# A change to a kernel

A Trainium2 kernel in raw Bass. Each change is traced through the code before it is run; then its result is given, and at the end why.

## The inputs

From the reference program:

~~~python
D_MODEL = 1024
BATCH = 1
SEQ = 256
DEPTH = 1
N_MEM = 256
MEM_HEADS = 4
MEM_HEAD_DIM = 128
MEM_WIDTH = MEM_HEADS * MEM_HEAD_DIM
GDN_HEADS = 4
GDN_HEAD_DIM = 128
GDN_WIDTH = GDN_HEADS * GDN_HEAD_DIM
GDN_CONV = 4
GDN_CHUNK = 64
CONV_WIDTH = 512
SHORT_CONV = 3
N_BRANCH = 3
N_EXPERTS = 32
TOP_K = 4
D_FF_EXPERT = 1024
SWIGLU_LIMIT = 7.0
SWIGLU_ALPHA = 1.702
MOE_BLOCK = 256
LN_EPS = 1e-5
RMS_EPS = 1e-6
DEEPNORM_ALPHA = (2 * DEPTH) ** 0.25
DEEPNORM_BETA = (8 * DEPTH) ** -0.25
IN_SPLIT_SIZES = (3 * GDN_WIDTH, GDN_HEADS, GDN_HEADS, GDN_WIDTH,
                  CONV_WIDTH, CONV_WIDTH, CONV_WIDTH, MEM_WIDTH, N_BRANCH * D_MODEL)
D_IN_PROJ = 3 * GDN_WIDTH + 2 * GDN_HEADS + GDN_WIDTH + 3 * CONV_WIDTH + MEM_WIDTH + N_BRANCH * D_MODEL
kernel_name = 'hybrid_gdn_shortconv_memxattn_moe_deepnorm'
_drawn_inputs = setup_inputs
def setup_inputs(seed: int = 0) -> dict:
    key = jax.random.key(seed)
    ks = jax.random.split(key, 24)
    f32 = jnp.float32
    L = DEPTH
    def nrm(k, shape, scale):
        return jax.random.normal(k, shape, f32) * scale
    dt = jnp.exp(jax.random.uniform(ks[7], (L, GDN_HEADS), f32, float(np.log(1e-3)), float(np.log(1e-1))))
    return {
        'x': nrm(ks[0], (BATCH, SEQ, D_MODEL), 1.0),
        'mem': nrm(ks[1], (BATCH, N_MEM, D_MODEL), 1.0),
        'ln0_g': 1.0 + nrm(ks[2], (D_MODEL,), 0.02),
        'ln0_b': nrm(ks[3], (D_MODEL,), 0.02),
        'w_in': nrm(ks[4], (L, D_MODEL, D_IN_PROJ), D_MODEL ** -0.5),
        'conv_qkv': nrm(ks[5], (L, GDN_CONV, 3 * GDN_WIDTH), GDN_CONV ** -0.5),
        'conv_mix': nrm(ks[6], (L, SHORT_CONV, CONV_WIDTH), SHORT_CONV ** -0.5),
        'a_log': jnp.log(jax.random.uniform(ks[8], (L, GDN_HEADS), f32, 1.0, 16.0)),
        'dt_bias': dt + jnp.log(-jnp.expm1(-dt)),
        'gdn_norm': 1.0 + nrm(ks[9], (L, GDN_HEAD_DIM), 0.02),
        'w_mem_kv': nrm(ks[10], (L, D_MODEL, 2 * MEM_WIDTH), D_MODEL ** -0.5),
        'w_br': nrm(ks[11], (L, N_BRANCH, GDN_WIDTH, D_MODEL), GDN_WIDTH ** -0.5),
        'w_o': nrm(ks[12], (L, D_MODEL, D_MODEL), DEEPNORM_BETA * D_MODEL ** -0.5),
        'ln1_g': 1.0 + nrm(ks[13], (L, D_MODEL), 0.02),
        'ln1_b': nrm(ks[14], (L, D_MODEL), 0.02),
        'w_router': nrm(ks[15], (L, D_MODEL, N_EXPERTS), D_MODEL ** -0.5),
        'b_router': nrm(ks[16], (L, N_EXPERTS), 0.01),
        'w_gate_up': nrm(ks[17], (L, N_EXPERTS, D_MODEL, 2 * D_FF_EXPERT), D_MODEL ** -0.5),
        'b_gate_up': nrm(ks[18], (L, N_EXPERTS, 2 * D_FF_EXPERT), 0.01),
        'w_down': nrm(ks[19], (L, N_EXPERTS, D_FF_EXPERT, D_MODEL), DEEPNORM_BETA * D_FF_EXPERT ** -0.5),
        'b_down': nrm(ks[20], (L, N_EXPERTS, D_MODEL), 0.01),
        'ln2_g': 1.0 + nrm(ks[21], (L, D_MODEL), 0.02),
        'ln2_b': nrm(ks[22], (L, D_MODEL), 0.02),
    }
def setup_inputs(seed=0):
    import zlib
    import numpy as np
    out = dict(_drawn_inputs(seed))
    spreads = {}
    factors = {'gdn_norm': 4.293,
     'b_router': 2.933,
     'b_gate_up': 8.0,
     'b_down': 8.0,
     'ln2_g': 2.751,
     'ln2_b': 2.828}
    for name, (base, spread) in spreads.items():
        noise = np.random.default_rng([zlib.crc32(name.encode()), seed]).standard_normal(out[name].shape)
        drawn = base * np.exp(spread * noise) if base else spread * noise
        out[name] = __import__('jax').numpy.asarray(drawn.astype(out[name].dtype))
    for name, factor in factors.items():
        out[name] = (out[name] * factor).astype(out[name].dtype)
    return out
~~~

## The kernel

This version passes the check below. Parts that the changes do not touch are left out, as marked.

~~~python
from contextlib import ExitStack
import concourse.bass as bass
from concourse import mybir
F32 = mybir.dt.float32
F32R = mybir.dt.float32r
I32 = mybir.dt.int32
U32 = mybir.dt.uint32
BF16 = mybir.dt.bfloat16
ALU = mybir.AluOpType
ACT = mybir.ActivationFunctionType
AX = mybir.AxisListType
P = 128
D = 1024
T = 256
NT = T // P
KD = D // P
H = 4
DH = 128
W = H * DH
NMEM = 256
CHUNK = 64
NPB = NT * H
# ... lines 23 to 29 left out
SLOT = 4096
RAW = 3
PIECE = SLOT // 4
SPLITS = 3
# ... lines 34 to 40 left out
RMS_EPS = 1e-6
ALPHA = 2 ** 0.25
LIMIT = 7.0
SWIGLU_ALPHA = 1.702
NOT_HERE = 1000.0
BIG = 1e30
C_QKV, C_AB = 0, 3 * W
C_Z = C_AB + 2 * H
C_XC, C_GB, C_GC, C_QM = C_Z + W, C_Z + 2 * W, C_Z + 3 * W, C_Z + 4 * W
C_GL = C_Z + 5 * W
# ... lines 51 to 63 stand in the diff
    + ["olen", "onorm"]
)
def mixer_schedule():
    order = [("memT", 0), ("prep", 0), ("memT", 1), ("prep", 1), ("memT", 2), ("memT", 3)]
    order += [("ln stats", t) for t in range(NT)] + [("prep", 2), ("prep", 3)] + [("ln root", t) for t in range(NT)]
# ... lines 69 to 87 stand in the diff
        order += [attention.pop(0)]
        order += [("g", s) for s in g[:2 if len(g) > KD - n else 1]]
        g = g[2 if len(g) > KD - n else 1:]
    assert not g and not attention
    for b in (2, 1, 0):
        order += [("gate", b, n) for n in range(KD)] if b < 2 else []
        for n in range(KD):
            order += [("br", b, n)]
            if b == 0:
                order += [("sum hi", n)] + ([("sum", n - 1)] if n else [])
            if b == 2:
                order += {0: [("g", "olen")], 3: [("g", "onorm")]}.get(n, [])
        order += [("sum", KD - 1)] if b == 0 else []
        order += [("ya", 0)] if b == 2 else []
    order += [("wo", 0, t) for t in range(NT)]
    order += [("wo", 1, 0), ("ln", 1, 0), ("wo", 1, 1), ("ln", 1, 1), ("x1T", 0, 0), ("x1T", 0, 1)]
    order += [("x1T", 1, 0), ("x1T", 1, 1), ("logits", 0), ("logits", 1)]
    order += [("rank", 0)]
# ... lines 106 to 108 left out
    for s in order:
# ... lines 110 to 127 left out
def hybrid_layer(nc, x, mem, ln0_g, ln0_b, w_in, conv_qkv, conv_mix, a_log, dt_bias, gdn_norm,
                 w_mem_kv, w_br, w_o, ln1_g, ln1_b, w_router, b_router, w_gate_up, b_gate_up,
                 w_down, b_down, ln2_g, ln2_b, out):
    with ExitStack() as ctx:
        def sb(name, shape, dt=F32, scope=ctx):
            return scope.enter_context(nc.sbuf_tensor(name, shape, dt))
        def sem(name):
            return ctx.enter_context(nc.semaphore(name))
# ... lines 136 to 138 left out
        ROW_B, N_ROWS = ROW_G + KD, ROW_G + 2 * KD
        ps = [ctx.enter_context(nc.psum_tensor(f"bank{n}", [P, 512], F32)) for n in range(8)]
        class Space:
            def __init__(self, tensor, size):
                self.tensor, self.size, self.used = tensor, size, 0
            def at(self, start, *shape):
# ... lines 145 to 152 left out
            def new(self, *shape):
                a, n = self.at(self.used, *shape), 1
                for k in shape:
                    n *= k
                self.used += n
                return a
        hx = sb("hx", [P, NT, D])
        raw01 = sb("raw", [P, 2, SLOT])
        ident = sb("ident", [P, P])
        ones = sb("ones", [P, P])
        before = sb("before", [P, P])
# ... lines 164 to 167 left out
        tiny = Space(sb("tiny", [P, 172]), 172)
        ln_stats = [[tiny.new(6) for _ in range(2)] for _ in range(NT)]
        ln_mv, ln_std, ln_rstd = tiny.new(NT, 2), tiny.new(NT), tiny.new(NT)
        eps_ln, eps_rms = tiny.new(1), tiny.new(1)
        pre_g, beta = tiny.new(NT, H), tiny.new(NT, H)
        gb_o = tiny.used
        t_a, t_b, t_c = tiny.new(NT, H), tiny.new(NT, H), tiny.new(NT, H)
        gb_cols = tiny.at(gb_o, 2, KD)
# ... lines 176 to 186 stand in the diff
        raw = [raw01[:, 0, :], raw01[:, 1, :], e.new(SLOT)]
        R = 1024
        o_pad = e.used; e.new(3 * R)
        squares = e.at(o_pad, 2 * H, T)
        T1, LTs = e.at(o_pad, NPB, CHUNK), [e.at(o_pad + R, NPB, CHUNK), e.at(o_pad + 2 * R, NPB, CHUNK)]
        nq, o_tok = e.at(o_pad, H, 2 * T), e.at(o_pad + 2 * R, NT, W)
        o_qkv = e.used; qkvT = e.new(12, T)
        qT, kT, vT = qkvT[:, 0:H, :], qkvT[:, H:2 * H, :], qkvT[:, 2 * H:3 * H, :]
        u_tok = e.at(o_qkv + R, NT, W)
        kbe, vbeta = e.at(o_qkv + R, NPB, P), e.at(o_qkv + 2 * R, NPB, P)
        o_eb = e.used; expg = e.new(NPB, P)
        state, vnew = e.at(o_eb, H, DH), e.at(o_eb + W, H, DH)
        LT = e.new(NPB, P)
        blocks = e.at(e.used, LEVELS + 1, P)
        kend = e.new(NPB, P)
        zs, qm, kmT = e.new(H, T), e.new(H, T), e.new(H, NMEM)
        assert e.used >= 4 * SLOT
        vm = e.new(NT, W)
        decayT_o = e.used; decayT = e.new(NPB, P)
        yaT = e.at(decayT_o, H, T)
        o_gb = e.used; gb, xc = e.new(H, T), e.new(H, T)
        first_gates = e.at(o_gb, KD, T)
# ... lines 209 to 224 left out
        block_upper, block_ones, negmask = (sb(n, [P, P], scope=early) for n in ("block_upper", "block_ones", "negmask"))
# ... lines 226 to 280 left out
        h_turned, h_split = sem("h_turned"), sem("h_split")
# ... lines 282 to 290 left out
        bank_free = [sem(f"bank_free{n}") for n in range(BANKS)]
        bank_hi = sem("bank_hi")
        x1_added = sem("x1_added")
        consts, pads = sem("consts"), sem("pads")
        cols_turned, cols_ready = sem("cols_turned"), sem("cols_ready")
        pool_chain, dve_chain, act_chain = sem("pool_chain"), sem("dve_chain"), sem("act_chain")
        ln_var, ln_root, ln_done = sem("ln_var"), sem("ln_root"), sem("ln_done")
# ... lines 298 to 304 stand in the diff
        ya_ready, ya_hi, ya_split = sem("ya_ready"), sem("ya_hi"), sem("ya_split")
        sum_ready, sum_hi = sem("sum_ready"), sem("sum_hi")
        r_max, r_exp, r_mask, r_sel, r_cols, r_items, r_turned = (sem(n) for n in (
            "r_max", "r_exp", "r_mask", "r_sel", "r_cols", "r_items", "r_turned"))
        moe_consts = sem("moe_consts")
        onehots, gathered, tokens_in = sem("onehots"), sem("gathered"), sem("tokens_in")
        rows_copied, x_turned, tokens_cut = sem("rows_copied"), sem("x_turned"), sem("tokens_cut")
# ... lines 312 to 342 left out
        def piece_views(q):
            n, j = q // 4, q % 4
            kind = MIXER_SLOTS[n][0]
            flat, hi, lo = raw[n % RAW], w_hi[:, q % SPLITS, :], w_lo[:, q % SPLITS, :]
            if kind == "br":
                k, src = H, flat.rearrange("p (k n) -> p k n", k=H)[:, :, 2 * P * j:2 * P * (j + 1)]
            elif kind in ("kv", "wo"):
                k, src = 2, flat.rearrange("p (k n) -> p k n", k=KD)[:, 2 * j:2 * j + 2, :]
            else:
                k, src = KD, flat.rearrange("p (k n) -> p k n", k=KD)[:, :, P * j:P * (j + 1)]
            return src, hi.rearrange("p (k n) -> p k n", k=k), lo.rearrange("p (k n) -> p k n", k=k)
        def as_f32(a):
            return a.bitcast(F32)
        GP, GD, GA = {}, {}, {}
        gp = gd = ga = 0
# ... lines 358 to 366 stand in the diff
        CHUNK_ROWS = [slice(CHUNK * n, CHUNK * (n + 1)) for n in range(P // CHUNK)]
        def act_gdn(act, name):
            a = nc.scalar
            if name == "decay":
                act.wait_ge(g_dve, GD["decay"])
                for n in range(2):
                    a.activation(expg[:, H * n:H * n + H, :].rearrange("p a b -> p (a b)"), ps[4 + n][:, :], ACT.Exp)
                a.activation(bexp, gcum, ACT.Exp).then_inc(g_act, 1)
                a.activation(kend_s, kend_s, ACT.Exp).then_inc(g_act, 1)
# ... lines 376 to 386 stand in the diff
                for p in range(NPB):
                    ins = a.activation(kend[:, p, :], ps[4 + p // 4][:, (p % 4) * P:(p % 4 + 1) * P], ACT.Copy,
                                       scale=kend_s[:, p // H, p % H:p % H + 1])
                ins.then_inc(g_act, 1)
            elif name.startswith("lx") and name != "lx0":
                act.wait_ge(g_pe, GP[name])
                a.copy(T1.rearrange("p a b -> p (a b)"), ps[4][:, :]).then_inc(g_act, 1)
            elif name == "kcum":
                act.wait_ge(g_pe, GP[name])
                for s, rows in enumerate(CHUNK_ROWS):
                    a.mul(nq_tiles[:, :, :, 3 * CHUNK * s:3 * CHUNK * s + CHUNK],
                          ps[4 + s][:, :].rearrange("p (t h n) -> p t h n", t=NT, h=H), -1.0)
                a.copy(nq_tiles[:, :, :, CHUNK:3 * CHUNK], qT.rearrange("p h (t n) -> p t h n", t=NT)).then_inc(g_act, 1)
            elif name.startswith("state"):
                c = int(name[5:])
                rows = CHUNK_ROWS[1 - c % 2]
                act.wait_ge(g_pe, GP[name])
# ... lines 404 to 410 stand in the diff
            mm, tr = nc.tensor.matmul, nc.tensor.transpose
            def out4(n):
                return ps[4 + n // 4][:, (n % 4) * P:(n % 4 + 1) * P]
            def spread(a, t, n):
                return a[:, t, n:n + 1].broadcast_to([P, P])
            def out_c(b, rows, p):
# ... lines 417 to 449 stand in the diff
                for p in range(NPB):
                    for rows in CHUNK_ROWS:
                        ins = mm(out_c(6, rows, p), chunk_T(kT, p)[:, rows], chunk_T(qT, p)[:, rows], start=True, stop=True)
            elif name == "tokens":
                pe.wait_ge(g_dve, GD["scores"])
                for p in range(NPB):
                    tr(out4(p), chunk_T(kT, p), ident[:])
                for p in range(NPB):
                    ins = tr(out4(NPB + p), chunk_T(vT, p), ident[:])
            elif name.startswith("lx"):
                n = int(name[2:])
                pe.wait_ge(g_pool, n + 1)
                pe.wait_ge(g_dve, GD["tokens"] if n == 0 else GD["lx0"] if n == 1 else GD[f"xlx{n - 1}"])
                pe.wait_ge(g_act, GA["tokens"])
                for p in range(NPB):
                    for rows in CHUNK_ROWS:
                        ins = mm(out_c(4, rows, p), LTs[n % 2][rows, p, :], ident[rows, rows] if n == 0 else X[rows, p, :],
                                 start=True, stop=True)
            elif name.startswith("xlx"):
                n = int(name[3:])
                pe.wait_ge(g_act, GA[f"lx{n}"])
                for p in range(NPB):
                    for rows in CHUNK_ROWS:
                        ins = mm(out_c(4, rows, p), T1[rows, p, :], XT[rows, p, :], start=True, stop=True)
                if n < LEVELS - 1:
                    for p in range(NPB):
                        for rows in CHUNK_ROWS:
                            ins = mm(out_c(6, rows, p), XT[rows, p, :], T1[rows, p, :], start=True, stop=True)
            elif name == "kcum":
                pe.wait_ge(g_dve, GD[f"xlx{LEVELS - 1}"])
                for p in range(NPB):
                    for s, rows in enumerate(CHUNK_ROWS):
                        mm(out_c(4 + s, slice(0, P), p), kbe[rows, p, :], XT[rows, p, :], start=True, stop=True)
                for p in range(NPB):
# ... lines 484 to 486 left out
            elif name == "vnew0":
                return
            elif name.startswith("vnew"):
                c = int(name[4:])
                pe.wait_ge(g_act, GA[f"state{c - 1}"])
                pe.wait_ge(g_dve, GD[f"state{c - 1}"])
                for h in range(H):
                    ins = mm(ps[6][:, h * DH:(h + 1) * DH], nq[:, h, c * P:(c + 1) * P], state[:, h, :],
                             start=(h == 0), stop=False, skip_group_check=True)
            elif name.startswith("state"):
                c = int(name[5:])
                t, rows, others = c // 2, CHUNK_ROWS[c % 2], CHUNK_ROWS[1 - c % 2]
                pe.wait_ge(g_dve, GD[f"vnew{c}"])
                new = vnew if c else u_tok[:, 0, :].rearrange("p (h n) -> p h n", h=H)
                for h in range(H):
                    ins = mm(ps[6][others, h * DH:(h + 1) * DH], decayTc[rows, t * H + h, :], new[rows, h, :],
                             start=(c == 0 and h == 0), stop=True, skip_group_check=True)
                if c < T // CHUNK - 1:
                    for h in range(H):
                        ins = mm(ps[5][:, h * DH:(h + 1) * DH], kend[rows, t * H + h, :], new[rows, h, :], start=True, stop=True)
            elif name == "olen":
                return
            elif name == "olen":
                return
            elif name == "onorm":
                pe.wait_ge(g_dve, GD["olen"])
                for t in range(NT):
                    for h in range(H):
                        n = h * NT + t
                        ins = tr(out4(n), o_tok[:, t, h * DH:(h + 1) * DH], ident[:])
            ins.then_inc(g_pe, 1)
        def dve_gdn(v, name, step):
            d = nc.vector
# ... lines 520 to 556 stand in the diff
                for rows in CHUNK_ROWS:
                    step(d.tensor_tensor(LTc[rows], LTc[rows], decayT[rows, :, rows], ALU.mult))
                for rows in CHUNK_ROWS:
                    d.tensor_tensor(decayTc[rows], decayT[rows, :, rows], ps[6][rows, :].rearrange("p (a n) -> p a n", a=NPB), ALU.mult)
                qv = qT.rearrange("p h (t n) -> p t h n", t=NT)
                ev = expg.rearrange("p (t h) n -> p t h n", t=NT)
                for t in range(NT):
                    ins = d.tensor_tensor(qv[:, t, :, :], qv[:, t, :, :], ev[:, t, :, :], ALU.mult)
                ins.then_inc(g_dve, 1)
            elif name == "tokens":
                v.wait_ge(g_pe, GP[name])
# ... lines 568 to 570 left out
                for t in range(NT):
                    scaled(vbeta, 6 + t, t, beta)
                v.wait_ge(g_act, GA[name])
                for t in range(NT):
                    ins = scaled(kbe, 4 + t, t, bexp)
                ins.then_inc(g_dve, 1)
            elif name == "lx0":
                v.wait_ge(g_pool, 1)
                d.tensor_tensor(XT, ident_8, LTs[0], ALU.subtract)
                v.wait_ge(g_pe, GP[name])
                d.tensor_tensor(X, ident_8, ps[4][:, :].rearrange("p (a n) -> p a n", a=NPB), ALU.subtract).then_inc(g_dve, 1)
            elif name.startswith("xlx"):
                v.wait_ge(g_pe, GP[name])
# ... lines 584 to 587 left out
                ins.then_inc(g_dve, 1)
            elif name == "kcum":
                v.wait_ge(g_pe, GP[name])
                for t in range(NT):
                    ins = d.tensor_copy(u_tok[:, t, :], ps[6 + t][:, :])
                ins.then_inc(g_dve, 1)
            elif name in ("vnew0", "state3"):
                return
            elif name.startswith("vnew"):
                c = int(name[4:])
                rows = CHUNK_ROWS[c % 2]
                v.wait_ge(g_pe, GP[name])
                d.tensor_tensor(flat(vnew)[rows, :], u_tok[rows, c // 2, :], ps[6][rows, :], ALU.add).then_inc(g_dve, 1)
            elif name.startswith("state"):
                c = int(name[5:])
                v.wait_ge(g_pe, GP[name])
                for h in range(H):
                    o = ps[5][:, h * DH:(h + 1) * DH]
                    if c == 0:
                        ins = d.tensor_copy(state[:, h, :], o)
                    else:
                        ins = d.scalar_tensor_tensor(out=state[:, h, :], in0=state[:, h, :],
                                                     scalar=chunk_decay[:, (c // 2) * H + h, c % 2:c % 2 + 1],
                                                     in1=o, op0=ALU.mult, op1=ALU.add)
                ins.then_inc(g_dve, 1)
                v.wait_ge(g_dve, GD[name])
            elif name == "olen":
# ... lines 615 to 621 stand in the diff
                                ALU.mult).then_inc(g_dve, 1)
            elif name == "onorm":
                v.wait_ge(g_pe, GP[name])
                for n in range(2):
                    for s in range(2):
                        def half(a, s):
                            return a.rearrange("p (m s n) -> p m s n", s=2, n=CHUNK)[:, :, s, :]
                        cols = slice(512 * n, 512 * n + 512)
                        ins = d.scalar_tensor_tensor(out=half(flat(yaT)[:, cols], s), in0=half(ps[4 + n][:, :], 1 - s),
                                                     scalar=small_cols[:, ROW_NORM:ROW_NORM + 1], in1=half(flat(zs)[:, cols], s),
                                                     op0=ALU.mult, op1=ALU.mult)
                ins.then_inc(ya_ready, 1)
        def wait_copied(eng, kind, count):
            units = [u for u in UNITS if u[0] == kind][:count]
            for b in range(BANKS):
                turns = [turn_of(u) for u in units if bank_of(u) == b]
                if turns:
                    eng.wait_ge(bank_free[b], max(turns))
        def wait_sums(eng, count):
            for c in range(max(0, count - BANKS), count):
                eng.wait_ge(bank_free[bank_of(("br", 0, c))], turn_of(("br", 0, c)))
        def prep_lo(eng, ops, q, who):
            if lo_engine(q) == who:
                src, hi, lo = piece_views(q)
                eng.wait_ge(split_hi, q + 1)
                ops.tensor_tensor(lo, src, as_f32(hi), ALU.subtract).then_inc(split_lo[who], 1)
        def slot_dma(sp, n, j=0):
            kind, c = MIXER_SLOTS[n]
            dst = raw[n % RAW]
            if kind == "br":
                dst, src = dst.rearrange("p (k n) -> p k n", k=H), w_br[0, c].rearrange("(k p) n -> p k n", p=P)
            else:
                m = {"kv": w_mem_kv, "in": w_in, "wo": w_o}[kind][0]
                dst = dst.rearrange("p (k n) -> p k n", k=KD)
                src = m.rearrange("(k p) n -> p k n", p=P)[:, :, c:c + W]
            if n >= RAW:
                raw_spent(sp, n - RAW)
            if kind == "kv":
                sp.dma_start(dst[:, 2 * j:2 * j + 2, :], src[:, 2 * j:2 * j + 2, :]).then_inc(piece_in[4 * n + j], 16)
            else:
                sp.dma_start(dst, src).then_inc(raw_in[n % RAW], 16)
# ... lines 663 to 667 left out
        def chunk_dma(sp, c, gu, dn, dst, landed):
            if c < 4:
                src = gu[4 * P * (c // 2):4 * P * (c // 2 + 1), :].rearrange("(p k) n -> p (k n)", k=4)
                src = src[:, SLOT * (c % 2):SLOT * (c % 2 + 1)]
            else:
                src = dn[4 * P * (c - 4):4 * P * (c - 3), :].rearrange("(p k) n -> p (k n)", k=4)
            sp.dma_start(dst, src).then_inc(landed, 16)
# ... lines 675 to 683 left out
        def chunk_spent(eng, m, items=0):
            i, c = items + m // EC, m % EC
            if c == 3:
                eng.wait_ge(gu_done, i + 1)
            elif c == 5:
                eng.wait_ge(down_done, i + 1)
            else:
                eng.wait_ge(chunks_used, 4 * i + (c + 1 if c < 3 else 4))
# ... lines 692 to 695 left out
        def _(sp):
            def bcast(dst, src, done):
                sp.dma_start(dst, src).then_inc(done, 16)
# ... lines 699 to 784 left out
        def _(pool):
            chain = [0]
            def step(ins):
                chain[0] += 1
                ins.then_inc(pool_chain, 1)
                pool.wait_ge(pool_chain, chain[0])
            eng = nc.gpsimd
# ... lines 792 to 795 left out
            eng.memset(eps_rms, RMS_EPS).then_inc(consts, 1)
            eng.memset(upad[:, :, 0:2], 0.0).then_inc(pads, 1)
# ... lines 798 to 809 left out
            def decay_masks():
# ... lines 811 to 814 left out
                eng.tensor_scalar(negmask[:], block_upper[:], -1.0, BIG, ALU.add, ALU.mult).then_inc(consts, 1)
            def level_mask_of(n):
                step(eng.tensor_tensor(level_mask[:, n, :], blocks[:, n + 1, :], blocks[:, n, :], ALU.subtract))
                step(eng.affine_select(out=level_mask[:, n, :], in_=level_mask[:, n, :], pattern=[[1, P]],
                                       compare_op=ALU.is_gt, fill=0.0, base=0, channel_multiplier=-1))
            def chunk_masks():
                for rows in CHUNK_ROWS:
                    step(eng.tensor_copy(chunk_ident[rows, :], ident[rows, rows]))
                    step(eng.tensor_copy(chunk_mask[rows, :, :], level_mask[rows, :, rows]))
# ... lines 824 to 826 left out
            MASK_LEVEL = {("g", "tokens"): 0}
            MASK_LEVEL.update({("g", f"lx{n - 1}"): n for n in range(1, LEVELS)})
            for s in SCHEDULE:
                if s[0] == "prep":
                    prep_lo(pool, eng, s[1], "pool")
                    if s[1] == 1:
                        block_masks(range(4, LEVELS + 1))
                    if s[1] == 3:
                        decay_masks()
                    if s[1] in LEVEL_AFTER:
# ... lines 837 to 842 stand in the diff
                        pool.wait_ge(g_dve, GD["scores"])
                    if n >= 2:
                        pool.wait_ge(g_pe, GP[f"lx{n - 2}"])
                    if n == 2:
                        pool.wait_ge(g_dve, GD["lx0"])
                    m = chunk_mask[:, n:n + 1, :].broadcast_to([P, NPB, CHUNK])
                    eng.tensor_tensor(LTs[n % 2], LTc, m, ALU.mult).then_inc(g_pool, 1)
            wait_sums(pool, KD)
            eng.iota(slot_iota.rearrange("p (a b) -> p a b", b=CAP), pattern=[[0, 2], [1, CAP]], base=-int(NOT_HERE),
                     channel_multiplier=0, allow_small_or_imprecise_dtypes=True)
            step(eng.iota(part_iota, pattern=[[0, P]], base=0, channel_multiplier=1,
                          allow_small_or_imprecise_dtypes=True))
            for r in range(1, 4):
                step(eng.tensor_scalar(part_iota[NE * r:NE * (r + 1), :], part_iota[NE * r:NE * (r + 1), :], float(-NE * r),
                                       None, ALU.add))
            eng.iota(e_iota, pattern=[[1, NE]], base=0, channel_multiplier=0,
                     allow_small_or_imprecise_dtypes=True)
            eng.memset(ranks, NOT_HERE)
            eng.memset(weights, 0.0)
            eng.memset(ids, 0.0).then_inc(moe_consts, 1)
        @block.scalar
        def _(act):
            chain = [0]
            a = nc.scalar
            def step(ins):
                chain[0] += 1
                ins.then_inc(act_chain, 1)
                act.wait_ge(act_chain, chain[0])
            def ln_root_of(n, t):
                act.wait_ge(ln_var, NT * n + t + 1)
                a.activation(ln_std[:, t:t + 1], ln_mv[:, t, 1:2], ACT.Sqrt, bias=eps_ln[:, 0:1]).then_inc(ln_root, 1)
            def bank(u, n=T):
                return ps[bank_of(u)][:, 0:n]
            def silu(n):
                act.wait_ge(bank_free[bank_of(("qkv", n))], turn_of(("qkv", n)))
                a.activation(qkvT[:, n, :], qkvT[:, n, :], ACT.Silu).then_inc(silu_done, 1)
            act.wait_ge(consts, 2)
            a.activation(ln_std[:, 0:1], eps_ln, ACT.Sqrt)
            for s in SCHEDULE:
# ... lines 882 to 885 left out
                if kind == "prep":
# ... lines 887 to 895 left out
                    src, hi, _ = piece_views(q)
                    a.copy(hi, src).then_inc(split_hi, 1)
# ... lines 898 to 917 left out
                elif kind == "qkv":
# ... lines 919 to 921 left out
                    a.activation(qkvT[:, s[1], :], bank(s), ACT.Copy,
                                 scale=small_cols[:, 36 + s[1]:37 + s[1]]).then_inc(first_tap, 1)
# ... lines 924 to 927 left out
                elif kind == "decay functions":
                    act.wait_ge(bank_free[bank_of(("abT", 0))], turn_of(("abT", 0)))
# ... lines 930 to 936 left out
                    a.activation(t_b, t_b, ACT.Ln, bias=1.0).then_inc(ab_act, 1)
                elif kind == "z":
                    a.activation(zs[:, s[1], :], bank(s), ACT.Silu).then_inc(free, 1)
                elif kind == "xc":
                    a.copy(xc[:, s[1], :], bank(s)).then_inc(free, 1)
                elif kind == "gb":
                    a.copy(gb[:, s[1], :], bank(s)).then_inc(free, 1)
                elif kind == "qm":
                    a.copy(qm[:, s[1], :], bank(s)).then_inc(free, 1)
                    if s[1] == 0:
                        act.wait_ge(yb_ready, 1)
                        wait_copied(act, "vm", 2)
                        a.copy(src_hi[:, H:2 * H, :], xc).then_inc(yb_hi, 1)
                elif kind == "score":
                    act.wait_ge(att_max, s[1] + 1)
                    for t in range(NT):
                        ins = a.activation(probs[:, s[1], t, :], ps[bank_of(s)][:, t * T:(t + 1) * T], ACT.Exp,
                                           bias=s_neg[:, s[1], t:t + 1], scale=DH ** -0.5,
# ... lines 955 to 979 left out
                elif kind == "x1T":
                    t, j = s[1:]
                    if j == 0:
                        for k in range(4):
                            ins = a.activation(x1T[:, k, t * P:(t + 1) * P], ps[bank_of(s)][:, k * P:(k + 1) * P],
                                               ACT.Identity, scale=small_cols[:, ROW_G + k:ROW_G + k + 1],
                                               bias=small_cols[:, ROW_B + k:ROW_B + k + 1])
                        ins.then_inc(free, 1)
                elif kind == "logits" and s[1] == 1:
                    for t in range(NT):
                        act.wait_ge(r_max, t + 1)
                        a.activation(el[:, t, :], logits[:, t, :], ACT.Exp, bias=r_neg[:, t:t + 1])
                        a.activation(top_e[:, t, 0:TOPK], top_v[:, t, 0:TOPK], ACT.Exp,
                                     bias=r_neg[:, t:t + 1], accum_out=r_sum[:, t:t + 1]).then_inc(r_exp, 1)
# ... lines 994 to 998 left out
            def item(i):
                copy_rows(i + 1)
                act.wait_ge(gate_cut, i + 1)
                a.activation(sig1, gate1, ACT.Sigmoid, scale=SWIGLU_ALPHA).then_inc(sig_done, 1)
# ... lines 1003 to 1017 left out
        def _(pe):
            mm = nc.tensor.matmul
            tr = nc.tensor.transpose
            def piece(q):
                pe.wait_ge(split_lo[lo_engine(q)], lo_count(q))
                _, hi, lo = piece_views(q)
# ... lines 1024 to 1028 left out
            def project(s, rhs_hi, rhs_lo, c=0, nk=KD):
                hi, lo = piece(PIECES_OF[s][-1])
                for k in range(nk):
                    if s == ("qkv", 0) and k % 4 == 0:
                        pe.wait_ge(h_split, 3 + k // 4)
# ... lines 1034 to 1056 left out
            def project_rows(s, lhs_hi, lhs_lo, sums=False, apart=False):
                both = [s, s[:-1] + (1,)]
                order = [(j, t) for j in range(4) for t in range(NT)]
                if sums:
                    order = [(j, t) for t in range(NT) for j in (0, 1)] + order[4:]
                if apart:
                    order = order[:4] + [(j, t) for t in range(NT) for j in (2, 3)]
# ... lines 1064 to 1090 left out
            for s in SCHEDULE:
# ... lines 1092 to 1094 left out
                if kind == "cols":
                    pe.wait_ge(rows_in, 80)
                    tr(ps[3][:, 0:N_ROWS], small_rows[:, :], ident[0:N_ROWS, 0:N_ROWS]).then_inc(cols_turned, 1)
# ... lines 1098 to 1130 left out
                elif kind == "abT":
                    pe.wait_ge(bank_free[bank_of(("ab", 0))], turn_of(("ab", 0)))
# ... lines 1133 to 1137 left out
                elif kind == "score":
                    wait_copied(pe, "qm", s[1] + 1)
# ... lines 1140 to 1196 left out
            def bias():
# ... lines 1198 to 1331 left out
        def _(v):
            d = nc.vector
            chain = [0]
            def step(ins):
                chain[0] += 1
                ins.then_inc(dve_chain, 1)
                v.wait_ge(dve_chain, chain[0])
            def half_stats(t, c):
                return d.bn_stats(ln_stats[t][c], hx[:, t, 512 * c:512 * c + 512])
            def variance(t):
                d.bn_aggr(ln_mv[:, t, :], tiny.at(12 * t, 12)).then_inc(ln_var, 1)
# ... lines 1343 to 1369 left out
            for s in SCHEDULE:
# ... lines 1371 to 1403 left out
                if kind == "log decay":
# ... lines 1405 to 1407 left out
                    d.tensor_tensor(g_log, t_c, ea.rearrange("p (a h) -> p a h", a=1).broadcast_to([P, NT, H]),
                                    ALU.mult).then_inc(g_dve_scal, 1)
# ... lines 1410 to 1432 left out
                if kind == "hT":
# ... lines 1434 to 1437 left out
                    d.tensor_tensor(lo, ps[4 + 2 * t + j][:, :].rearrange("p (a b) -> p a b", b=P), as_f32(hi),
                                    ALU.subtract).then_inc(h_split, 1)
# ... lines 1440 to 1444 left out
                if kind in ("memT", "ym"):
                    hi_parts += 1
                    v.wait_ge(bank_hi, hi_parts)
                    if kind == "memT":
                        hi, lo = (p[:, 2 * s[1]:2 * s[1] + 2, :] for p in (src_hi, src_lo))
                        src = bk[:, :].rearrange("p (a b) -> p a b", a=2)
                    else:
                        hi, lo = (p[:, s[1], :] for p in (src_hi, src_lo))
                        src = bk[:, 0:T]
                    d.tensor_tensor(lo, src, as_f32(hi), ALU.subtract).then_inc(free, 1)
                elif kind == "qkv":
                    c = s[1]
                    o = qkvT[:, c, :]
                    v.wait_ge(first_tap, c + 1)
                    for back in range(1, 4):
                        tap = 12 * (3 - back) + c
                        ins = d.scalar_tensor_tensor(out=o[:, back:T], in0=bk[:, 0:T - back], scalar=small_cols[:, tap:tap + 1],
                                                     in1=o[:, back:T], op0=ALU.mult, op1=ALU.add)
# ... lines 1463 to 1471 stand in the diff
                elif kind == "abT":
                    full()
                    v.wait_ge(adt_in, 32)
                    ab = bk[:, 0:NT * 2 * H].rearrange("p (t n) -> p t n", t=NT)
                    for t in range(NT):
                        step(d.tensor_tensor(pre_g[:, t, :], ab[:, t, 0:H], adt[:, 1, :], ALU.add))
                    d.tensor_copy(beta, ab[:, :, H:2 * H]).then_inc(free, 1)
                elif kind == "gc":
                    full()
                    if s[1] == 0:
                        wait_copied(v, "xc", 4)
                        v.wait_ge(pads, 1)
                    d.tensor_tensor(upad[:, s[1], 2:2 + T], bk[:, 0:T], xc[:, s[1], :], ALU.mult).then_inc(free, 1)
                elif kind == "gb":
                    c = s[1]
                    if c == 0:
                        wait_copied(v, "gc", 4)
                    o = xc[:, c, :]
                    step(d.tensor_scalar(o, upad[:, c, 0:T], small_cols[:, ROW_MIX + c:ROW_MIX + c + 1], None, ALU.mult))
                    for j in range(1, 3):
                        step(d.scalar_tensor_tensor(out=o, in0=upad[:, c, j:j + T], scalar=small_cols[:, ROW_MIX + 4 * j + c:ROW_MIX + 4 * j + c + 1],
                                                    in1=o, op0=ALU.mult, op1=ALU.add))
# ... lines 1494 to 1497 left out
                elif kind == "qm" and s[1] == 1:
                    v.wait_ge(yb_hi, 1)
                    d.tensor_tensor(src_lo[:, H:2 * H, :], xc, as_f32(src_hi[:, H:2 * H, :]), ALU.subtract).then_inc(yb_split, 1)
                elif kind == "score":
# ... lines 1502 to 1504 left out
                    d.tensor_scalar(s_neg[:, h, :], s_max[:, h, :], -DH ** -0.5, None, ALU.mult).then_inc(att_max, 1)
                elif kind == "br":
# ... lines 1507 to 1512 left out
                    else:
# ... lines 1514 to 1516 left out
                        if b == 1:
                            d.tensor_tensor(m, bk[:, 0:T], m, ALU.add).then_inc(free, 1)
                        else:
                            d.tensor_tensor(bk[:, 0:T], bk[:, 0:T], m, ALU.add).then_inc(sum_ready, 1)
                elif kind == "wo":
# ... lines 1522 to 1524 left out
                    d.scalar_tensor_tensor(out=o, in0=o, scalar=ALPHA, in1=bk[:, :], op0=ALU.mult, op1=ALU.add).then_inc(free, 1)
# ... lines 1526 to 1537 left out
                elif kind == "logits":
# ... lines 1539 to 1543 left out
                    d.tensor_tensor(logits[:, t, :], bk[:, 0:NE], br_bc[:], ALU.add).then_inc(free, 1)
# ... lines 1545 to 1575 left out
            def copy_tokens(i):
# ... lines 1577 to 1581 left out
                d.tensor_tensor(slots, slots, over_slots(1), ALU.add).then_inc(tokens_in, 1)
            def hidden(i):
# ... lines 1584 to 1591 left out
                d.scalar_tensor_tensor(out=h_tok, in0=ps[2][:, :], scalar=1.0, in1=gate1, op0=ALU.add, op1=ALU.mult).then_inc(hid_done, 1)
# ... lines 1593 to 1622 left out
            def further_items():
# ... lines 1624 to 1634 left out
                d.tensor_scalar(count_i[0:1, :], ps[3][0:1, 1:2], float(NE), None, ALU.add).then_inc(r_sel, 1)
# ... lines 1636 to 1650 left out
            for t in range(NT):
# ... lines 1652 to 1655 left out
                d.bn_aggr(ln_mv[:, t, :], tiny.at(12 * t, 12)).then_inc(ln_var, 1)
            for t in range(NT):
# ... lines 1658 to 1660 left out
                for c in range(2):
# ... lines 1662 to 1664 left out
                    d.scalar_tensor_tensor(out=o, in0=o, scalar=ln_rstd[:, t:t + 1],
                                           in1=lnp2[:, 1, 512 * c:512 * c + 512], op0=ALU.mult, op1=ALU.add).then_inc(half_out, 1)
# ... lines 1667 to 1688 left out
~~~

## The check

Each version is built for the chip and then run in the instruction-level simulator with its race detector on. The run must end, and the outputs must be finite and agree with the reference within bounds. A version can fail by a data race, a semaphore race, a deadlock, NaN or inf, wrong values, a read of memory that it has not written, or a refusal by the build. The simulator fills memory that was never written with NaN and refuses most reads of bytes that still belong to an earlier tile.

## Change 1, to the kernel above

~~~diff
--- before.py
+++ after.py
@@ -51,13 +51,13 @@
 MIXER_SLOTS = (
     [("kv", 0), ("kv", W)]
     + [("in", C_QKV + W * n) for n in range(3)]
-    + [("in", c) for c in (C_Z, C_XC, C_GC, C_GB, C_QM)]
+    + [("in", c) for c in (C_XC, C_GC, C_GB, C_QM, C_Z)]
     + [s for b in (2, 1, 0) for s in (("in", C_GL + D * b), ("in", C_GL + D * b + W), ("br", b))]
     + [("wo", 0), ("wo", W)]
 )
 N_MIX = len(MIXER_SLOTS)
 GDN_STEPS = (
-    ["scalars", "decay", "norms", "lengths", "scores", "tokens"]
+    ["norms", "scalars", "decay", "scores", "tokens"]
     + ["lx0"] + [f"{half}{n}" for n in range(1, LEVELS) for half in ("lx", "xlx")]
     + ["kcum"]
     + [f"{half}{n}" for n in range(T // CHUNK) for half in ("vnew", "state")]
@@ -69,19 +69,19 @@
     order += [("km", 0), ("ln", 0, 0), ("prep", 4), ("prep", 5), ("ln", 0, 1), ("prep", 6), ("km copy",), ("prep", 7), ("prep", 8)]
     order += [("hT", t, j) for t in range(NT) for j in range(2)] + [("prep", 9), ("vm", 0), ("prep", 10), ("vm", 1), ("cols",)]
     order += [("ab split",)]
-    order += [("qkv", 0), ("qkv", 1), ("ab", 0), ("qkv", 2), ("abT", 0), ("qkv", 3), ("decay functions",)]
-    order += [("qkv", 4), ("qkv", 5), ("log decay",), ("qkv", 6), ("qkv", 7)] + [("g", "scalars"), ("qkv", 8), ("qkv", 9), ("g", "decay")]
-    order += [("qkv", 10), ("qkv", 11)]
-    g = [s for s in GDN_STEPS if s not in ("scalars", "decay", "olen", "onorm")]
-    long = [(kind, n) for kind in ("z", "xc", "gc", "gb", "qm") for n in range(4)]
-    order += [long.pop(0) for _ in range(2)]
+    order += [("qkv", 0), ("qkv", 1), ("ab", 0), ("qkv", 2), ("abT", 0)] + [("qkv", n) for n in range(3, 12)]
+    order += [("decay functions",), ("g", "norms")]
+    g = [s for s in GDN_STEPS if s not in ("norms", "scalars", "decay", "olen", "onorm")]
+    long = [(kind, n) for kind in ("xc", "gc", "gb", "qm", "z") for n in range(4)]
+    at = {("xc", 1): [("log decay",)], ("xc", 2): [("g", "scalars")], ("xc", 3): [("g", "decay")]}
     for unit in long:
-        order += [unit]
-        if unit not in (("xc", 0), ("xc", 2)):
+        order += [unit] + at.get(unit, [])
+        if unit[0] != "xc" and unit != ("gc", 0):
             order += [("g", g.pop(0))]
         if unit[0] == "qm":
             order += [("score", unit[1])] + ([("soft", unit[1] - 1)] if unit[1] else [])
-    order += [("soft", H - 1)]
+        if unit == ("z", 0):
+            order += [("soft", H - 1)]
     attention = [("pT", 0), ("pT", 1), ("ym", 0), ("pT", 2), ("ym", 1), ("pT", 3), ("ym", 2), ("ym", 3)]
     for n in range(KD):
         order += [("gate", 2, n)]
@@ -176,11 +176,12 @@
         ids_o = tiny.used
         g_log, ea = tiny.new(NT, H), tiny.new(H)
         gcum, bexp, kend_s = tiny.new(NT, H), tiny.new(NT, H), tiny.new(NT, H)
+        beta_k = t_a
         chunk_decay = tiny.new(NPB, 2)
         ids, cnt, ext, ext2 = tiny.at(ids_o, ITEMS), *(tiny.at(ids_o + ITEMS + n, 1) for n in range(3))
         assert ids_o + ITEMS + 3 <= tiny.used
         o_ss, o_rs = tiny.new(NPB), tiny.new(NPB)
-        inv_norm = tiny.new(NT, 2 * H)
+        o_eps, log_k = tiny.new(NT, H), tiny.new(NT, H)
         early = ExitStack()
         EARLY = 21900 + SLOT
         e = Space(sb("early", [P, EARLY], scope=early), EARLY)
@@ -298,7 +299,7 @@
         silu_done = sem("silu_done")
         g_pe, g_dve, g_act, g_pool = sem("g_pe"), sem("g_dve"), sem("g_act"), sem("g_pool")
         ab_split, ab_act = sem("ab_split"), sem("ab_act")
-        g_dve_scal, g_dve_sq = sem("g_dve_scal"), sem("g_dve_sq")
+        g_dve_scal, squared = sem("g_dve_scal"), sem("squared")
         att_max, att_p = sem("att_max"), sem("att_p")
         gated = sem("gated")
         yb_ready, yb_hi, yb_split = sem("yb_ready"), sem("yb_hi"), sem("yb_split")
@@ -358,9 +359,9 @@
         for name in GDN_STEPS:
             gp += name not in ("vnew0", "olen")
             GP[name] = gp
-            ga += {"lx0": 0, "decay": 3, "norms": 1, "tokens": 1, "kcum": 1, "olen": 1}.get(name, 1 if name.startswith(("lx", "state")) else 0)
+            ga += {"lx0": 0, "decay": 3, "norms": 2, "tokens": 1, "kcum": 1, "olen": 1}.get(name, 1 if name.startswith(("lx", "state")) else 0)
             GA[name] = ga
-            gd += {"lx0": 1, "scalars": 1, "decay": 1, "norms": 1, "lengths": 1, "scores": 1, "tokens": 1, "olen": 2, "kcum": 1, "vnew0": 0, "state3": 0}.get(
+            gd += {"lx0": 1, "scalars": 1, "decay": 1, "norms": 1, "scores": 1, "tokens": 1, "olen": 2, "kcum": 1, "vnew0": 0, "state3": 0}.get(
                 name, 1 if name.startswith(("xlx", "vnew", "state")) else 0)
             GD[name] = gd
         nq_tiles = nq.rearrange("p h (t n) -> p t h n", t=NT)
@@ -376,11 +377,10 @@
                 a.activation(decayT, decayT, ACT.Exp).then_inc(g_act, 1)
             elif name == "norms":
                 act.wait_ge(g_pe, GP["norms"])
-                for t in range(NT):
-                    for n in range(2):
-                        ins = a.activation(inv_norm[:, t, 4 * n:4 * n + 4], ps[4 + 2 * t + n][:, 0::P], ACT.Sqrt,
-                                           bias=eps_rms[:, 0:1])
-                ins.then_inc(g_act, 1)
+                a.activation(log_k, ps[5][:, 0:NPB].rearrange("p (t h) -> p t h", t=NT), ACT.Ln,
+                             bias=eps_rms[:, 0:1]).then_inc(g_act, 1)
+                act.wait_ge(g_act, GA["norms"] - 1)
+                a.activation(beta_k, log_k, ACT.Exp, scale=-0.5).then_inc(g_act, 1)
             elif name == "tokens":
                 act.wait_ge(g_pe, GP["tokens"])
                 act.wait_ge(g_act, GA["decay"])
@@ -404,7 +404,7 @@
                 a.copy(o_tok[rows, c // 2, :], ps[6][rows, :]).then_inc(g_act, 1)
             elif name == "olen":
                 act.wait_ge(g_dve, GD["state3"] + 1)
-                a.activation(o_rs, o_ss, ACT.Sqrt, bias=eps_rms[:, 0:1], scale=1.0 / DH).then_inc(g_act, 1)
+                a.activation(o_rs, o_ss, ACT.Sqrt).then_inc(g_act, 1)
         def pt4(h):
             return pT[:, 2 * (h % 2):2 * (h % 2) + 2, :]
         def pe_gdn(pe, name):
@@ -417,33 +417,27 @@
                 return ps[b][rows, p * CHUNK:(p + 1) * CHUNK]
             def chunk_T(a, p):
                 return a[:, p % H, (p // H) * P:(p // H + 1) * P]
-            if name == "scalars":
+            if name == "norms":
+                pe.wait_ge(squared, 2 * H)
+                pe.wait_ge(h_split, 2 * NT)
+                for n in range(2 * H):
+                    for t in range(NT):
+                        at = t * H + n % H
+                        ins = mm(ps[4 + n // H][:, at:at + 1], squares[:, n, t * P:(t + 1) * P], ones[:, 0:1], start=True, stop=True)
+            elif name == "scalars":
                 pe.wait_ge(g_dve_scal, 1)
                 pe.wait_ge(consts, 3)
                 mm(ps[3][:, 0:NPB], block_upper[:], g_log, start=True, stop=True)
                 ins = mm(ps[3][:, NPB:2 * NPB], block_ones[:], g_log, start=True, stop=True)
             elif name == "decay":
                 pe.wait_ge(g_dve, GD["scalars"])
-                pe.wait_ge(h_split, 2 * NT)
                 for p in range(NPB):
                     mm(out4(p), spread(g_log, p // H, p % H), block_upper[:], start=True, stop=True)
                 for p in range(NPB):
-                    ins = mm(out4(NPB + p), spread(beta, p // H, p % H), ident[:], start=True, stop=True)
-            elif name == "norms":
-                pe.wait_ge(g_dve_sq, 1)
+                    ins = mm(out4(NPB + p), spread(beta_k, p // H, p % H), ident[:], start=True, stop=True)
+            elif name == "scores":
                 pe.wait_ge(g_dve, GD["decay"])
-                pe.wait_ge(g_act, GA["decay"])
-                for t in range(NT):
-                    for n in range(2 * H):
-                        ins = mm(out4(t * 2 * H + n), squares[:, n, t * P:(t + 1) * P], ones[:], start=True, stop=True)
-            elif name == "lengths":
-                pe.wait_ge(g_dve, GD["norms"])
-                for n in range(2 * H):
-                    for t in range(NT):
-                        ins = mm(ps[4 + n // 2][:, (n % 2) * T + t * P:(n % 2) * T + (t + 1) * P],
-                                 spread(inv_norm, t, n), ident[:], start=True, stop=True)
-            elif name == "scores":
-                pe.wait_ge(g_dve, GD["lengths"])
+                pe.wait_ge(g_act, GA["decay"] - 2)
                 for p in range(NPB):
                     for rows in CHUNK_ROWS:
                         mm(out_c(4, rows, p), chunk_T(kT, p)[:, rows], chunk_T(kT, p)[:, rows], start=True, stop=True)
@@ -520,37 +514,31 @@
             def flat(a):
                 return a.rearrange("p a b -> p (a b)")
             ident_8 = chunk_ident[:].rearrange("p (a n) -> p a n", a=1).broadcast_to([P, NPB, CHUNK])
-            if name == "scalars":
+            if name == "norms":
+                v.wait_ge(g_pe, GP[name])
+                d.tensor_scalar(o_eps, ps[4][:, 0:NPB].rearrange("p (t h) -> p t h", t=NT), RMS_EPS, RMS_EPS * DH,
+                                ALU.add, ALU.mult).then_inc(g_dve, 1)
+            elif name == "scalars":
+                v.wait_ge(g_act, GA["norms"])
+                step(d.tensor_tensor(beta_k, beta_k, beta, ALU.mult))
                 v.wait_ge(g_pe, GP[name])
                 step(d.tensor_copy(gcum, ps[3][:, 0:NPB].rearrange("p (t h) -> p t h", t=NT)))
-                d.tensor_tensor(kend_s, ps[3][:, NPB:2 * NPB].rearrange("p (t h) -> p t h", t=NT), gcum,
+                step(d.scalar_tensor_tensor(out=log_k, in0=log_k, scalar=0.5, in1=gcum, op0=ALU.mult, op1=ALU.add))
+                d.tensor_tensor(kend_s, ps[3][:, NPB:2 * NPB].rearrange("p (t h) -> p t h", t=NT), log_k,
                                 ALU.subtract).then_inc(g_dve, 1)
             elif name == "decay":
                 v.wait_ge(g_pe, GP[name])
                 for p in range(NPB):
                     d.scalar_tensor_tensor(out=decayT[:, p, :], in0=ps[4 + p // 4][:, (p % 4) * P:(p % 4 + 1) * P],
-                                           scalar=gcum[:, p // H, p % H:p % H + 1], in1=negmask[:],
+                                           scalar=log_k[:, p // H, p % H:p % H + 1], in1=negmask[:],
                                            op0=ALU.subtract, op1=ALU.add)
                 for n in range(2):
                     ins = d.tensor_copy(flat(LT[:, H * n:H * n + H, :]), ps[6 + n][:, :])
                 ins.then_inc(g_dve, 1)
-            elif name == "norms":
+            elif name == "scores":
                 v.wait_ge(g_act, GA["decay"])
-                step(d.tensor_tensor(bexp, bexp, beta, ALU.mult))
+                step(d.tensor_tensor(bexp, bexp, beta_k, ALU.mult))
                 step(d.tensor_copy(chunk_decay, expg[:, :, CHUNK - 1::CHUNK]))
-                v.wait_ge(g_act, GA[name])
-                d.reciprocal(inv_norm, inv_norm).then_inc(g_dve, 1)
-            elif name == "lengths":
-                v.wait_ge(g_pe, GP[name])
-                for n in range(2):
-                    o = flat(kT)[:, 512 * n:512 * n + 512]
-                    d.tensor_tensor(o, o, ps[6 + n][:, :], ALU.mult)
-                for n in range(2):
-                    o = flat(qT)[:, 512 * n:512 * n + 512]
-                    ins = d.scalar_tensor_tensor(out=o, in0=o, scalar=DH ** -0.5, in1=ps[4 + n][:, :],
-                                                 op0=ALU.mult, op1=ALU.mult)
-                ins.then_inc(g_dve, 1)
-            elif name == "scores":
                 v.wait_ge(g_pe, GP[name])
                 for rows in CHUNK_ROWS:
                     step(d.tensor_tensor(LTc[rows], LT[rows, :, rows], ps[4][rows, :].rearrange("p (a n) -> p a n", a=NPB), ALU.mult))
@@ -615,7 +603,9 @@
                 v.wait_ge(g_act, GA["state3"])
                 of = o_tok.rearrange("p t (h n) -> p (t h) n", h=H)
                 step(d.tensor_tensor(LT, of, of, ALU.mult))
-                d.tensor_reduce(o_ss, LT, AX.X, ALU.add).then_inc(g_dve, 1)
+                step(d.tensor_reduce(o_ss, LT, AX.X, ALU.add))
+                d.scalar_tensor_tensor(out=o_ss, in0=o_ss, scalar=1.0 / DH, in1=o_eps.rearrange("p t h -> p (t h)"),
+                                       op0=ALU.mult, op1=ALU.add).then_inc(g_dve, 1)
                 v.wait_ge(g_act, GA[name])
                 step(d.reciprocal(o_rs, o_rs))
                 d.tensor_tensor(of, of, o_rs.rearrange("p (a b) -> p a b", b=1).broadcast_to([P, NPB, P]),
@@ -837,6 +827,18 @@
                         level_mask_of(LEVEL_AFTER[s[1]])
                     if s[1] == 22:
                         chunk_masks()
+                if s[0] == "qkv" and 1 <= s[1] <= 2 * H:
+                    c = s[1] - 1
+                    pool.wait_ge(silu_done, c + 1)
+                    if c < H:
+                        def halves(a):
+                            return a.rearrange("p (t s n) -> p t s n", t=NT, s=2)
+                        for k in range(2):
+                            src = halves(qkvT[:, c, :])[:, :, 1 - k, :]
+                            ins = eng.tensor_tensor(halves(squares[:, c, :])[:, :, k, :], src, src, ALU.mult)
+                    else:
+                        ins = eng.tensor_tensor(squares[:, c, :], qkvT[:, c, :], qkvT[:, c, :], ALU.mult)
+                    ins.then_inc(squared, 1)
                 if s in MASK_LEVEL:
                     n = MASK_LEVEL[s]
                     if n == 0:
@@ -1463,9 +1465,6 @@
                         if back < 3:
                             step(ins)
                     ins.then_inc(free, 1)
-                    if c == 11:
-                        v.wait_ge(silu_done, 12)
-                        d.tensor_tensor(squares, qkvT[:, 0:2 * H, :], qkvT[:, 0:2 * H, :], ALU.mult).then_inc(g_dve_sq, 1)
                 elif kind == "ab":
                     full()
                     d.tensor_copy(ab_rows[0:2 * H, :], bk[0:2 * H, 0:T]).then_inc(free, 1)
~~~

### Trace

Step 1, hunks in order.
- `MIXER_SLOTS`, `GDN_STEPS`: z's weights move last; "norms" leads, "lengths" goes.
- Schedule: all qkv units run before "decay functions"; log decay, scalars and decay sit at xc 1, 2, 3; z comes last.
- tiny: `beta_k = t_a`; `inv_norm` becomes `o_eps`, `log_k`.
- Semaphores: `g_dve_sq` becomes `squared`.
- Counts: GA norms 2; GD loses lengths.
- ACT: Ln on bank 5, then Exp; plain Sqrt in olen.
- PE: norms into banks 4 and 5, N=1; decay spreads `beta_k`; scores waits change.
- DVE: norms, scalars, decay, scores, olen rewritten.
- Pool: squares at qkv 1..8. The DVE squares block is removed.

Step 2, schedule counts. After the filter `g` holds scores, tokens, lx0, ten lx/xlx (XT levels 1..5 for a 64 chunk), kcum, and eight vnew/state: 22. The loop pops at gc 1..3, gb 0..3, qm 0..3, z 0..3: 15, leaving 7. In the gate loop, `len(g) > KD - n` starts as 7 > 8, false, so one per trip; n=0..6 take 7, and n=7 takes an empty slice. Both asserts hold. Slot order xc, gc, gb, qm, z matches `long`. The code building `PIECES_OF` is left out.

Step 3, semaphore values. GA: norms 2, scalars 2, decay 5, scores 5, tokens 6. GD: norms 1, scalars 2, decay 3, scores 4, tokens 5. GP: norms 1, scalars 2, decay 3, scores 4. ACT emits two increments in norms and three in decay, DVE one in each of its steps, PE one each. All match, and the final `GD["state3"] + 1` is met by the new last operation of olen.

Step 4, squares. Pool at `("qkv", c+1)` waits `silu_done` c+1. Could this hang? Silu c needs qkv c, whose piece 8+c was prepared earlier: `("prep", 10)` already stands before qkv 0, so preps run about two ahead. With silu c issued at qkv c+1 there is no cycle. The ACT lines that place `silu` are left out; a batch at qkv 11 would hang, but nothing printed shows one. PE waits `squared` 8, raised once per c = 0..7. Squares occupy `o_pad`..+2048, overlapping `T1` and `LTs[0]`; Pool writes `LTs[0]` only after `GD["scores"]`, which follows PE norms. Whether left-out lines alias `o_pad` during early qkv cannot be seen.

Step 5, the removed block. It held `silu_done` 12, which covered vT (chunks 8..11). Who orders PE's vT transposes now? PE scores waits `g_act` ≥ 3, from ACT instructions placed after all qkv units. ScalarE is a strict FIFO, as the Trainium skill's TensorE page says, and the code's multi-operation increments use its completion order throughout. So silu 11 precedes if issued within the qkv units. PE scores runs before tokens. Closed on that condition.

Step 6, banks. PE norms writes banks 4 and 5 after `h_split` 4, whose DVE subtract reads all of hT's banks. Each column is a single start/stop group; clearing bits does not clear data, per the PSUM page of the Trainium skill, so columns 0..7 survive. DVE reads bank 4, ACT bank 5. PE decay overwrites banks 4..7 after `GD["scalars"]` = 2; DVE reached it after its own norms read and after waiting `GA["norms"]`. PE scores writes banks 4 and 6: ACT's two expg reads precede bexp's increment, value 3, which is `GA["decay"] - 2`; banks 6 and 7 were read before `GD["decay"]`. tokens then writes banks 5 and 7, already released.

Step 7, small tiles. tiny used: 24+8+2+16+24+12+24+16+16+16 = 158 of 172, unchanged. `log_k`: ACT Ln, increment, own wait for 1, Exp into `beta_k`; DVE waits 2 and rewrites both with `step` before kend_s. PE's spread of `beta_k` waits `GD["scalars"]`. The scores step multiplies bexp after `GA["decay"]` = 5, which also covers decayT and expg. `beta`, copied at abT, is read many waited steps later. `o_eps` is read after waits on `g_dve` in the state steps.

Step 8, is `t_a` still live? ACT norms overwrites it before log decay runs on DVE at xc 1. The printed end of log decay reads `t_c` and `ea`, and ACT's last softplus operation is in place on `t_b`. The remaining readers are left out. If log decay read `t_a`, values would be wrong or racing. pre_g, t_b and t_c suffice for max plus log. `gb_cols` covers t_a and t_b too; its write is also left out, so this stays open as a risk.

Step 9, arithmetic for k. log_k = gcum + 0.5 ln(|k|²+eps). decayT = exp(g_i − g_j)/|k_j|, and LT carries beta_i/|k_i|, so LTc has both norms. decayTc has 1/|k_j|. kend_s = total − log_k gives 1/|k|. bexp·beta_k gives beta·e^g/|k| for kbe. vbeta keeps `beta`. expg and bexp start from pure gcum. Every use of k has one norm per factor.

Step 10, arithmetic for q. q is now unscaled, so o is larger by s with s² = DH(|q|²+eps). Then mean(o²)+eps becomes mean(o'²)+eps·s²; `ALU.add RMS_EPS, ALU.mult RMS_EPS*DH` yields exactly that. Row halves: chunk c's output lands in `CHUNK_ROWS[1 - c % 2]`, and square half k takes source half 1−k. Chunk 0 goes to rows 64..127, and k=1 reads half 0: match. Columns t·H+h match `o_ss`.

Step 11, pool masks. tokens now follows gc 2 (piece 26), and `chunk_masks` stands at prep 22, earlier in Pool's program. kend overlays `blocks`, whose last reads precede `chunk_masks`; later Pool pieces feed PE before tokens where `lo_engine` names Pool (left out).

Step 12, z late. zs is written at z 0..3; DVE onorm comes after ACT's state3, later in ACT's queue, and olen waits `GA["state3"]`. `first_gates` reuses gb and xc only at gates, after qm. An assert on soft ordering would be trivial: soft 3 precedes pT 0.

Step 13, operand rules. Pool touches only SBUF. VectorE operations have one PSUM input each. The Ln bias is a [P,1] column.

Step 14, weighing. No printed line fails. The riskiest access is `beta_k` over `t_a`, backed by the printed end of log decay reading `t_c`; next is Pool's early wait on `silu_done`, backed by the preps running ahead. The forecast is a pass.

Verdict before the run: it passes the check (chance of passing: 80 in 100).

### Result

The version failed with a data race.

~~~text
PsumBankConflict: PSUM bank conflict (core 0): PE WRITE(bank5) and the earlier Activation READ(bank5) both use PSUM bank 5, partitions 0-31, and nothing orders them: the earlier instruction is Activation instruction #138 and engine PE is only synchronized with Activation instructions through #136.
Prior Instruction I-1045 : ACT Activation out=[dt.float32@early_set+4288:[[25996, 128], [256, 2], [512, 4], [1, 64]]] in=[dt.float32@bank5_set:[[512, 128], [1, 512]], 0, -1, 0] func=ActivationFunctionType.Identity 
Current Instruction I-2931 :  PE Matmult out=[dt.float32@bank5_set:[[512, 128], [1, 128]]] in=[dt.float32@early_set+8192:[[25996, 64], [1, 128]], dt.float32@early_set+12288:[[25996, 64], [1, 128]]] start_tensor_calc=True stop_tensor_calc=True tile_size=(64, 128) tile_position=(0, 0) 
~~~

## Trying a fix

The late write is PE's `state0` matmul into `ps[5]`: 128 columns, contraction over 64 rows. The earlier read is ACT's second `kcum` `a.mul` on bank 5, instruction #138, and PE is synchronized only through #136. PE's `state0` waits only for `GD["vnew0"]`, which equals `GD["kcum"]`; that DVE step copies banks 6 and 7 and never waits for ACT's `kcum`. The new `long` order and loop skip rule place `kcum` at z 2 and `state0` in the first gate trip. Before, `kcum` followed qm 3, ahead of score 3, whose ACT work likely ordered the read indirectly. A repair can make PE wait for `GA["kcum"]` before writing bank 5. Later states inherit ACT order from `vnew`; other printed GDN bank reuses have their waits.

~~~diff
--- before.py
+++ after.py
@@ -492,4 +492,5 @@
                 t, rows, others = c // 2, CHUNK_ROWS[c % 2], CHUNK_ROWS[1 - c % 2]
                 pe.wait_ge(g_dve, GD[f"vnew{c}"])
+                pe.wait_ge(g_act, GA["kcum"])
                 new = vnew if c else u_tok[:, 0, :].rearrange("p (h n) -> p h n", h=H)
                 for h in range(H):
~~~

ACT raises `GA["kcum"]` on the copy after both bank reads, so PE cannot overwrite bank 5 early. ACT's `kcum` needs only PE's earlier `kcum`, and the next `g_act` increment, in `state0`, waits for PE's `state0`; no cycle or count change results. For later states the wait is already met. A fault in the unseen code after `state0`, or wrong values from the new norm arithmetic, could still surface; the printed lines show neither. Chance of passing: 83 in 100.

The patched version passed the check.

The patched version passed, which bears out the missing wait. The patch cures the fault: PE's bank 5 write now follows both ACT reads. The patched version was not run on a chip. The wait decides only `state0`; later states already meet it. It also holds `state0`'s bank 6 matmuls behind ACT's `kcum`, which they do not need, and keeps the whole change. What formerly ordered the read rests on left-out lines.

## Why change 1 failed

The Trainium skill's PSUM page gives the rule: accesses by two engines to one bank and quadrant need a semaphore between them. Before the change the same `state` lines had no direct wait either; likely a PE wait in the units between met a later ACT increment. On a chip an overlap raises `PSUM_COLLISION` and mostly gives wrong reads.

The trace in hindsight. Step 6 was incomplete. It followed banks 4 to 7 through norms, decay, scores and "tokens then writes banks 5 and 7, already released", then stopped. `kcum` and the `vnew`/`state` steps were not examined for banks, though step 2 had counted the pops that place them. Running the pop loop for both schedules would have shown the eight units between `kcum` and `state0` (score 3, soft 2, soft 3, gate (2,0), pT 0, `vnew0`, gate (2,1), pT 1) shrink to four: z 3, `vnew0` (which issues nothing on PE), gate (2,0) and pT 0.

Step 12 speaks of an "assert on soft ordering"; the printed schedule code has only `assert not g and not attention`, and the rest of that code is left out. Step 3 calls the operation that raises `GD["state3"] + 1` the last of olen, and gives DVE one increment per step. That operation writes `o_ss`; the reciprocal and the multiply into `of` follow it, and the multiply raises olen's second increment, as the count of 2 in GD says. Step 14 ranked `beta_k` and Pool's squares highest; the message names neither, and the patched version passes with both as the change wrote them. Its "No printed line fails" was false: the printed wait of PE `state` does not order its bank 5 write after ACT `kcum`. The totals of steps 2 and 7 hold when recounted, with `LEVELS` taken as 6 (its line is left out): 22 steps, 15 pops, 7 left, and 158 of 172 in `tiny`.

To carry over. When a change reorders a schedule, recheck every step, edited or not, that reads or writes a PSUM bank: for each other engine that last accessed the same bank and quadrant, require an order by waits, direct or through other engines, since units formerly in between may have supplied it.
